# A change to a kernel

A Trainium2 kernel in raw Bass. Each change is traced through the code before it is run; then its result is given, and at the end why.

## The inputs

From the reference program:

~~~python
D_MODEL = 2048
BATCH = 1
SEQ = 256
DEPTH = 2
CHUNK = 64
MIX_A = D_MODEL
MIX_B = D_MODEL
MIX = MIX_A + MIX_B
H_A = 8
DV_A = MIX_A // H_A
DK_A = DV_A // 2
QK_A = H_A * DK_A
H_B = 8
DB = MIX_B // H_B
CONV_W = 4
LRU_C = 8.0
EPS = 1e-6
SEG_SIZES = [2 * QK_A, MIX_A, MIX_A, MIX_A, H_A, H_A, MIX_B, MIX_B]
SPLIT_AT = [int(s) for s in np.cumsum(SEG_SIZES)[:-1]]
N_IN = int(sum(SEG_SIZES))
DEPTH_2 = 4
N_MIXERS = 3
HEAD_DIM = 128
MIX_WIDTH = (3 * D_MODEL) // 4
MIX_HEADS = MIX_WIDTH // HEAD_DIM
MEM_WIDTH = D_MODEL // 4
MEM_HEADS = MEM_WIDTH // HEAD_DIM
BRANCH_WIDTH = MIX_WIDTH + MEM_WIDTH
N_MEM = 256
GMLP_GROUP = 128
Q_BLOCK = 128
DIFF_HEAD_DIM = HEAD_DIM // 2
REL_BUCKETS = 32
REL_MAX_DIST = 128
NEG = -1e30
A_IN = 2 * MIX_WIDTH + MEM_WIDTH + BRANCH_WIDTH
B_IN = 3 * MIX_WIDTH + MIX_HEADS + MEM_WIDTH + BRANCH_WIDTH
C_IN = 3 * MIX_WIDTH + MEM_WIDTH + BRANCH_WIDTH
N_A = (DEPTH_2 + 2) // 3
N_B = (DEPTH_2 + 1) // 3
N_C = DEPTH_2 // 3
def setup_inputs(seed=0):
    out = dict(first_inputs(seed))
    for name, value in second_inputs(seed + 1).items():
        if name != "x":
            out[name + "_2"] = value
    return out
def setup_inputs(seed=0):
    import zlib
    import numpy as np
    out = dict(_drawn_inputs(seed))
    spreads = {}
    factors = {'i_bias': 8.0,
     'head_norm_g': 4.263,
     'b_a': 8.0,
     'b_x': 8.0,
     'mem_norm_g_2': 8.0,
     'mem_q_norm_g_2': 8.0,
     'mem_k_norm_g_2': 8.0,
     'a_ln_g_2': 5.253,
     'a_ln_b_2': 8.0,
     'b_q_norm_g_2': 8.0,
     'b_k_norm_g_2': 8.0,
     'c_q_norm_g_2': 8.0,
     'c_k_norm_g_2': 7.994,
     'c_subln_g_2': 8.0}
    for name, (base, spread) in spreads.items():
        noise = np.random.default_rng([zlib.crc32(name.encode()), seed]).standard_normal(out[name].shape)
        drawn = base * np.exp(spread * noise) if base else spread * noise
        out[name] = __import__('jax').numpy.asarray(drawn.astype(out[name].dtype))
    for name, factor in factors.items():
        out[name] = (out[name] * factor).astype(out[name].dtype)
    return out
~~~

## The kernel

This version passes the check below. Parts that the changes do not touch are left out, as marked.

~~~python
from contextlib import ExitStack
import concourse.bass as bass
import numpy as np
from concourse import mybir
F32 = mybir.dt.float32
F32R = mybir.dt.float32r
U16 = mybir.dt.uint16
ALU = mybir.AluOpType
ACT = mybir.ActivationFunctionType
AX = mybir.AxisListType
P = 128
D = 2048
S = 256
KT = D // P
CH = 512
NB = 8
KB = KT // NB
RING = 4
LEAD = 3
FIRST = 2
MEM_AT = (0, 3, 5, 7)
TBC = 16
EPS = 1e-6
HA = 8
DV = 256
COL_QK, COL_V, COL_O, COL_ZA = 0, 2048, 4096, 6144
COL_G = 8192
COL_XB = 8208
COL_ZB = 10256
MIXW = 1536
MH = 12
NG, HG, QC, LB, LW, BA, BX, LM = 0, 16, 32, 96, 112, 176, 192, 208
NPAR = 224
NG2, FGN, MQ, MK_, BQ, BK, CQ, CK, CS = 0, 64, 80, 84, 88, 89, 90, 91, 92
NPAR2 = 93
C_ID, C_TRI, C_CAUSAL, C_BLK, C_BMUL, C_ONE = 0, 128, 384, 768, 1152, 1280
N_CONST = C_ONE + 1
def bucket_onehot():
    oh = np.zeros((32, 384), np.float32)
    first = BUCKET_FIRST
    for r in range(383):
        rel = r - 255
        n = abs(rel)
        b = n if n < 8 else 8 + sum(n >= f for f in first)
        oh[(16 if rel > 0 else 0) + b, r] = 1.0
    return oh
BUCKET_FIRST = (12, 16, 23, 32, 46, 64, 91)
# ... lines 48 to 60 left out
class Piece:
    def __init__(self, kind, *, l=0, j=0, h=0, hh=0, m=0, p=0, i=0, a=0, r=0, w=0, grp=0,
                 src=None, dst=None, ready=None, kt0=0, gain=None, rs=None, sub=0, store=None, hn=None,
                 taps=0, bias=0, g=None, two=False, cols=0, weights=None, xt=None, chunk=None, mode=None,
                 bank=None, gives=None, at=None, pt=None, ms=None, to=None, form=None, par=0, emptied=None,
                 order=None, times=None, twin=None, buf=None):
        self.kind = kind
        self.l, self.j, self.h, self.hh, self.m, self.p = l, j, h, hh, m, p
        self.i, self.a, self.r, self.w, self.grp = i, a, r, w, grp
        self.src, self.ready, self.dst, self.kt0, self.gain, self.store = src, ready, dst, kt0, gain, store
        self.rs, self.sub, self.taps, self.bias, self.to = rs, sub, taps, bias, to
        self.two, self.cols, self.weights = two, cols, weights
        self.hn, self.g, self.xt, self.chunk, self.at, self.pt, self.ms = hn, g, xt, chunk, at, pt, ms
        self.mode, self.bank, self.gives = mode, bank, gives
        self.times, self.twin, self.buf = times, twin, buf
        self.form, self.par, self.emptied, self.order = form, par, emptied, order
BANKS = {
    "tp": {"tr": "tp_lo", "t1": "tp_lo"}, "qt": {"tr": "qt_out", "t1": "qt_out"}, "rx": {"nm": "rx_out"},
    "gates_mm": {"nm": "gr_in"}, "gates_col": {"tr": "gc_out"},
    "ms": {"sc": "ms_p"}, "mo": {"nm": "mo_out", "sc": "mo_out"},
    "lgate": {"tr": "lw_out"}, "pt": {"tr": "pt_out"}, "pv": {"nm": "pv_out"}, "pvt": {"t1": "pv_out"}, "lm": {"sc": "lm_exp"},
    "sv": {"sc": "sv_out", "nm": "sv_out"}, "params": {"tr": "par_out"}, "tbias": {"nm": "tb_out"},
    "wst": {"tr": "ws_out", "t1": "ws_out"}, "ct": {"tr": "ct_out"}, "cz": {"tr": "lrz_y"},
}
EMPTIED = {"hn": "hn_out", "vt": "vt_out", "cq": "cq_x", "cx": "cx_x", "mv": "mv_out", "to": "to_out",
           "gt": "gt_out", "zb": "zb_out", "ge": "ge_x", "ox": "ox_out"}
ISSUE, JOIN, LOW = 7, 5, 2
TIMES = {"jn_hi": 2, "jn_lo": 2, "tp_pe": 2, "tp_hi": 2, "tp_lo": 2, "ge_o": 2, "ge_x": 2, "ge_y": 2, "ge_t": 2}
class Plan:
    def __init__(self):
        self.slots = []
        self.at = {}
        self.chunks = 0
        self.blocks = 0
        self.emptier = [None, None]
    def here(self):
        return len(self.slots)
    def piece(self, slot, kind, **kw):
        p = Piece(kind, **kw)
        self.at.setdefault(slot, []).append(p)
        return p
    def empty(self, n):
        self.slots += [None] * n
    def chunk(self, weights, form, src, kind, need=None, order=None, **kw):
        par = self.chunks % 2
        c = Piece("chunk", weights=weights, form=form, src=src, par=par, emptied=self.emptier[par],
                  order=order or range(NB))
        self.chunks += 1
        for i in range(NB):
            self.slots.append((c, i, self.blocks, (need or {}).get(i)))
            self.blocks += 1
        c.done = self.blocks
        e = self.piece(self.here(), kind, chunk=c, **kw)
        self.emptier[par] = (EMPTIED[kind], e)
        return e
    def pair(self, a, b, ends, need=None):
        cs = []
        for weights, form, src, kind, kw in (a, b):
            par = self.chunks % 2
            cs.append(Piece("chunk", weights=weights, form=form, src=src, par=par, emptied=self.emptier[par],
                            order=kw.pop("order", None) or range(NB)))
            self.chunks += 1
        out, start = [], 0
        for end in ends:
            for c, (_, _, _, kind, kw) in zip(cs, (a, b)):
                for i in range(start, end):
                    self.slots.append((c, i, self.blocks, (need or {}).get(i) if c is cs[0] else None))
                    self.blocks += 1
                if end == NB:
                    c.done = self.blocks
                    e = self.piece(self.here(), kind, chunk=c, **kw)
                    self.emptier[c.par] = (EMPTIED[kind], e)
                    out.append((e, self.here()))
            start = end
        return out
    def close(self):
        self.empty(max(self.at) + 1 - self.here())
        count, last, holder, used = {}, {}, {}, {}
        for s in range(self.here()):
# ... lines 140 to 143 left out
            for p in here:
                p.n = count.get(p.kind, 0)
                count[p.kind] = p.n + 1
                p.last = dict(last)
                p.used = dict(used)
                p.prev = {}
                kind = "pvt" if p.kind == "pv" and p.mode == "C" else p.kind
# ... lines 151 to 160 left out
def make_plan():
    pl = Plan()
    def tp(slot, src, ready, dst, kt0, gain):
        return pl.piece(slot, "tp", src=src, ready=ready, dst=dst, kt0=kt0, gain=gain)
    def apart(slot, src, ready, buf):
        q = pl.piece(slot, "apart", src=src, ready=ready, buf=buf)
        pl.piece(slot + ISSUE, "turn", at=q, buf=buf)
        return q
    def xbar(slot, src, ready, dst, kt0, gain, buf, join=JOIN):
        q = apart(slot, src, ready, buf)
        p = pl.piece(slot + join, "join", dst=dst, kt0=kt0, gain=gain, at=q, buf=buf)
        pl.piece(slot + join + LOW, "low", at=p, buf=buf)
        return p
    def tiles(pieces, signal="tp_lo", where=(0, 2, 4, 6)):
        if signal == "tp_lo":
            return {i + h: ("jn_lo" if p.kind == "join" else signal, p, h) for i, p in zip(where, pieces)
                    for h in range(2)}
        return {i: (signal, p) for i, p in zip(where, pieces)}
    def gate_rows(slot, two):
        pl.piece(slot, "gates_row", two=two)
        for r in range(2):
            pl.piece(slot + 2 + 2 * r, "gates_ser", two=two, r=r)
        pl.piece(slot + 6, "gates_sum", two=two)
        if two:
            pl.piece(slot + 8, "gates_exp")
# ... lines 186 to 193 left out
    for j in range(4):
        mem_tp.append(tp(FIRST + (-1, 2, 6, 9)[j], "x%d" % j, ("x_in%d" % j, 16), "y", 4 * j,
                         ("mg", 4 * j, 1)))
        pl.piece(FIRST + 4 * j - (1 if j else -1), "sq", j=j, ready=("x_in%d" % j, 16))
# ... lines 198 to 200 left out
    for i in range(4):
        keys = (("w_mem_kv_2", i, 0, 0), "tok", "y", "hn", dict(rs="m", sub=4))
        values = (("w_mem_kv_2", i, 512, 0), "tok", "y", "vt", dict(rs="m", store=("mv", i)))
        if i == 0:
            _, (hn, _) = pl.pair(values, keys, (2, 4, 6, 8), need=tiles(mem_tp))
        else:
            hn = pl.chunk(*keys[:4], **keys[4])
        pl.piece(pl.here() + 3, "qt", hn=hn, gain=("par2", MK_ + i), dst="kt", store=("mk", i))
        if i:
            pl.chunk(*values[:4], **values[4])
        pl.piece(pl.here() - (1 if i == 0 else 6), "sq", j=i, ready=("tokens_in%d" % i, 16))
        xt.append(tp(pl.here() - (1 if i == 0 else 4), "x%d" % i, ("tokens_in%d" % i, 16), "u", 4 * i,
                     ("par", NG + 4 * i, 1)))
    for l in range(2):
        base = pl.here()
        pl.piece(base + 1, "rs", dst="x")
        pl.piece(base + 5, "rxd")
        pl.piece(base + 6, "rx")
        for j in range(4):
            cq = pl.chunk(("w_in", l, COL_QK + CH * j, 0), "tok", "u", "cq", need=tiles(xt) if j == 0 else None)
            pl.piece(pl.here() + 1, "ct", to="cq", at=cq)
            for r in range(2):
                pl.piece(pl.here() + 2 + r, "conv", to="cq", r=r, l=l, taps=QC + 4 * j)
            pl.piece(pl.here() + 4, "cqs", j=j)
        pl.piece(base + 33, "gates_w", cols=16, weights=("w_in", l, COL_G))
        g = pl.piece(base + 36, "gates_mm", xt=xt[3])
        pl.piece(base + 39, "gates_in", g=g, l=l, two=True)
        gate_rows(base + 40, True)
        pl.piece(base + 47, "spread", l=l)
        pl.piece(base + 51, "gates_col", g=g, two=True)
        ya, lr = [], []
        for p in range(4):
            pl.chunk(("w_in", l, COL_V + CH * p, 0), "tok", "u", "mv")
            pl.chunk(("w_in", l, COL_O + CH * p, 0), "tok", "u", "to")
            pl.chunk(("w_in", l, COL_ZA + CH * p, 0), "tok", "u", "gt")
            s = pl.here()
            for hh in range(2):
                ms = pl.piece(s + 1 + 2 * hh, "ms", l=l, h=2 * p + hh)
                pl.piece(s + 2 + 2 * hh, "mo", ms=ms, l=l, h=2 * p + hh, hh=hh)
            mf = pl.piece(s + 5, "mf", l=l, p=p)
            gain = ("par", l * NPAR + HG + 4 * p, 1)
            ya.append(tp(s + 8, "o", ("mf_out", mf), "y", 12, gain) if p == 3 else
                      xbar(s + 8, "o", ("mf_out", mf), "y", 4 * p, gain, "m"))
        def lru_in(p):
            cx = pl.chunk(("w_in", l, COL_XB + CH * p, 0), "tok", "u", "cx")
            pl.piece(pl.here() + 1, "ct", to="cx", at=cx)
            for r in range(2):
                pl.piece(pl.here() + 2 + r, "conv", to="cx", r=r, l=l, taps=LW + 4 * p, bias=LB + 4 * p)
            c = pl.here() + 1
            c += 4 if p == 0 else 2
            for w in range(2):
                pl.piece(pl.here() + 4 + w if p == 0 else pl.here() - 2 + 2 * w, "wax", w=w)
            pl.piece(c + 1, "cvs")
            for w in range(2):
                pl.piece(c + 3 + w, "lgate", l=l, p=p, w=w)
            pl.piece(c + 5, "lru", l=l, p=p)
            pl.piece(c + 6, "lrq", l=l, p=p)
            pl.piece(c + 6, "lri", l=l, p=p)
            pl.piece(c + 7, "lra", l=l, p=p)
            pl.piece(c + 8, "lrt", l=l, p=p)
            pl.piece(c + 9, "lrs", l=l, p=p)
        def lru_gate(p):
            zb = pl.chunk(("w_in", l, COL_ZB + CH * p, 0), "tok", "u", "zb")
            pl.piece(pl.here() + 3, "cz", at=zb)
            pl.piece(pl.here() + 5, "lrz", l=l, p=p)
            lr.append(pl.piece(pl.here() + 7, "lry", l=l, p=p))
        pl.piece(pl.here() + 5, "load_wax", l=l, p=0)
        lru_in(0)
        for j in range(4):
            pl.chunk(("w_out", l, CH * j, 0), "tok", "y", "ox", j=j, store=False,
                     need=tiles(ya) if j == 0 else None)
        for p in range(4):
            if p:
                pl.piece(pl.here(), "load_wax", l=l, p=p)
                lru_in(p)
            lru_gate(p)
        h0 = pl.here()
        xt = []
        oxs = pl.pair(*((("w_out", l, CH * j, D), "tok", "y", "ox", dict(j=j, store=False)) for j in range(2)),
                      (6, 8), need=tiles(lr, "yb_lo"))
        for j in range(4):
            if j >= 2:
                ox = pl.chunk(("w_out", l, CH * j, D), "tok", "y", "ox", j=j, store=False)
                oxs.append((ox, pl.here()))
            ox, o = oxs[j]
            pl.piece(o, "sq", j=j, ready=("ox_out", ox))
            gain = ("par2", FGN + 4 * j, 1) if l else ("par", NPAR + NG + 4 * j, 1)
            xt.append(tp(o + 1, "x3", ("ox_out", ox), "u", 12, gain) if j == 3 else
                      xbar(o + 1, "x%d" % j, ("ox_out", ox), "u", 4 * j, gain, "u%d" % (j % 2)))
    pl.piece(h0 + 12, "load_fg")
    pl.piece(pl.here() + 1, "rs", dst="f")
    for j in range(4):
        fn = pl.piece(pl.here() + 2 + j, "fnorm", j=j)
        pl.piece(pl.here() + 3 + j, "sq", j=j, ready=("fn_out", fn))
    for i in range(4):
        kind = "ABCA"[i]
        w_in = {"A": ("a_w_in_2", i // 3), "B": ("b_w_in_2", 0), "C": ("c_w_in_2", 0)}[kind]
        col_mq = {"A": 2 * MIXW, "B": 3 * MIXW + MH, "C": 3 * MIXW}[kind]
        col_g = col_mq + 512
        base = pl.here()
        pl.piece(base + 1, "load_kv", i=i)
        need = tiles(xt)
        def gate(grp):
            pl.chunk(w_in + (col_g + CH * grp, 0), "tok", "u", "gt")
        def queries(col, sub, gain, dst, need=None):
            hn = pl.chunk(w_in + (col, 0), "tok", "u", "hn", need=need, rs="x", sub=sub)
            pl.piece(pl.here() + 3, "qt", hn=hn, gain=gain, dst=dst, store=None)
        def attention(mode, grp, slot):
            late = mode == "C"
            heads = []
            for step in range(6):
# ... lines 312 to 318 left out
                if step < 4:
                    h = 4 * grp + step
                    if late:
                        pl.piece(s - 2, "cb", h=h)
                    at = [pl.piece(s, "lm" if mode == "mem" else "lg", mode=mode, j=step, h=h, m=m,
                                   bank="nm" if m else "sc", i=i, gives="lg_l") for m in range(2 if late else 1)]
                    at[0].twin = at[-1]
                    for m, a in enumerate(at):
                        pl.piece(s + 1 + m, "ex", mode=mode, m=m, at=[a])
                    heads.append([at, pl.piece(s + 2, "pr", mode=mode, j=step, at=at), None])
            if late:
                pl.piece(s, "fc")
            fi = pl.piece(s + 2, "fi")
            gain = ("par2", CS, 0) if late else None
            return (tp(s + 4, "o", ("fi_out", fi), "y", 8, gain) if grp == 2 else
                    xbar(s + 3, "o", ("fi_out", fi), "y", 4 * grp, gain, "a" if kind == "A" else "b",
                         4 if grp == 3 else JOIN))
        if kind == "A":
            pl.piece(base + 3, "wst_in", a=i // 3)
            pl.piece(base + 20, "wst", a=i // 3, r=0)
            pl.piece(base + 21, "wst", a=i // 3, r=1)
            for j in range(3):
                pl.chunk(w_in + (MIXW + CH * j, 0), "tok", "u", "ge", to=("vg", j), need=need)
                pl.piece(pl.here() + 1, "lst", a=i // 3, j=j)
                need = None
            pl.piece(base + 3 + 4 * (i == 0), "rs", dst="x", times="f" if i == 0 else None)
            for j in range(3):
                pl.piece(pl.here() + 2 + 2 * j, "ln", a=i // 3, j=j)
            queries(col_mq, 4, ("par2", MQ + i, "mem"), "qt")
            gate(3)
            tm = attention("mem", 3, pl.here() - NB + 4)
            ts = []
            for grp in range(3):
                pl.chunk(w_in + (CH * grp, 0), "tok", "u", "ge", to=("ug", grp))
                gate(grp)
                sv = pl.piece(pl.here() + 1, "sv", grp=grp)
                ts.append(tp(pl.here() + 4, "o", ("sv_out", sv), "y", 8, None) if grp == 2 else
                          xbar(pl.here() + 4, "o", ("sv_out", sv), "y", 4 * grp, None, "a" if grp else "a0"))
        else:
            queries(col_mq, 4, ("par2", MQ + i, "mem"), "qt", need=need)
            pl.piece(base + 3, "rs", dst="x")
            gate(3)
            tm = attention("mem", 3, pl.here() - NB + 4)
            if kind == "B":
                pl.piece(base + 6, "rxd")
                pl.piece(base + 7, "rx")
                pl.piece(base + 6, "gates_w", cols=MH, weights=("b_w_in_2", 0, 3 * MIXW))
                g = pl.piece(base + 9, "gates_mm", xt=xt[3])
                pl.piece(base + 12, "gates_in", g=g, l=2, two=False)
                gate_rows(base + 13, False)
                pl.piece(base + 21, "gates_col", g=g, two=False)
                pl.piece(base + 21, "spread", l=2)
            ts = []
            sub, gq, gk = (4, BQ, BK) if kind == "B" else (8, CQ, CK)
            for grp in range(3):
                queries(CH * grp, sub, ("par2", gq, kind), "qt")
                queries(MIXW + CH * grp, sub, ("par2", gk), "kt")
                pl.chunk(w_in + (2 * MIXW + CH * grp, 0), "tok", "u", "vt", rs="x", store=None)
                h = pl.here()
                gate(grp)
                if kind == "B" and grp:
                    pl.piece(h - 4, "spread_in", grp=grp)
                ts.append(attention(kind, grp, h - 3 if kind == "B" else h - 4))
        need = tiles([ts[0], ts[1], tm, ts[2]])
        order = [0, 1, 2, 3, 6, 7, 4, 5]
        xt = []
        oxs = pl.pair(*((("w_out_2", i, CH * j, 0), "tok", "y", "ox", dict(j=j, store=i == 3, order=order))
                        for j in range(2)), (6, 8), need=need)
        for j in range(4):
            if j >= 2:
                ox = pl.chunk(("w_out_2", i, CH * j, 0), "tok", "y", "ox", j=j, store=i == 3)
                oxs.append((ox, pl.here()))
            ox, o = oxs[j]
            if i < 3:
                pl.piece(o, "sq", j=j, ready=("ox_out", ox))
                gain = ("par2", NG2 + 16 * (i + 1) + 4 * j, 1)
                xt.append(tp(o + 1, "x3", ("ox_out", ox), "u", 12, gain) if j == 3 else
                          xbar(o + 1, "x%d" % j, ("ox_out", ox), "u", 4 * j, gain, "u%d" % (j % 2)))
    return pl.close()
def log1p_poly(x, s, s2, acc, step, parts=(0, 1, 2)):
# ... lines 399 to 413 left out
def program(nc, A, out):
    pl = make_plan()
    V, SC_E, T, G = nc.vector, nc.scalar, nc.tensor, nc.gpsimd
    with ExitStack() as ctx:
        def sb(name, shape, dt=F32):
            return ctx.enter_context(nc.sbuf_tensor(name, shape, dt))
        def bank(name, n):
            return ctx.enter_context(nc.psum_tensor(name, [P, n, 512], F32))
        sems = {}
        def sem(name):
            if name not in sems:
                sems[name] = ctx.enter_context(nc.semaphore(name))
            return sems[name]
        RAW = sb("weights_raw", [P, RING, KB, CH])
        WH = sb("weights_hi", [P, RING, KB, CH], F32R)
        WL = sb("weights_lo", [P, RING, KB, CH], F32R)
        ACTS = {"u": (sb("u_hi", [P, KT, S], F32R), sb("u_lo", [P, KT, S], F32R)),
                "y": (sb("y_hi", [P, KT, S], F32R), sb("y_lo", [P, KT, S], F32R))}
        X = sb("x_rows", [P, 2, D])
        CST = sb("constants_sb", [P, N_CONST])
        PAR = sb("params_one", [P, 2 * NPAR])
        PAR2 = sb("params_two", [P, NPAR2])
        PARQ = sb("query_gains", [P, NPAR2])
        SM = sb("smalls", [P, 256])
        with nc.sbuf_tensor("qk_rounded", [P, 4096], F32R) as QKR:
            with nc.sbuf_tensor("work_rounded", [P, 13824], F32R) as WR:
                pass
        QKB = sb("qk_tiles", [P, 4096])
        W = sb("work", [P, 13824])
        ACC = bank("acc", 4)
        TR = bank("tr", 2)
        SCB = bank("sc", 1)
        NMB = bank("nm", 1)
        rwd = nc.dram_tensor("row_scratch", [3, MH, S], F32).ap()
        kvd = nc.dram_tensor("kv_scratch", [4, 2, P, 1024], F32).ap()
        tbd = nc.dram_tensor("bias_scratch", [MH, TBC, 384], F32).ap()
        def view(t, at, *dims):
            n = int(np.prod(dims))
            v = t[:, at:at + n]
            if len(dims) == 2:
                v = v.rearrange("p (a b) -> p a b", b=dims[1])
            if len(dims) == 3:
                v = v.rearrange("p (a b c) -> p a b c", b=dims[1], c=dims[2])
            return v
        ID = CST[:, C_ID:C_ID + P]
        ONE = CST[:, C_ONE:C_ONE + 1].to_broadcast([P, P])
        TZ = view(W, 0, 2, 512)
        XT = view(W, 0, 2, 512)
        SZ = view(W, 1024, 2, 512)
        O = view(W, 2048, 2, 512)
        JK = view(W, 3072, 512)
        VB4 = view(W, 3584, 2, 2, 257)
        TO = view(W, 4612, 2, 512)
        E = view(W, 5636, 384)
        PTM = view(W, 6020, 384)
        XP = view(W, 6404, 4, 259)
        CV = view(W, 7440, 4, 256)
        TRB = view(W, 9488, 4, 256)
        TIB = view(W, 10512, 4, 256)
        SQB = view(W, 11536, 4, 256)
        ZT = view(W, 12560, 4, 256)
        ROWS_L = view(W, 10512, 7, 256)
        RSP_L = view(W, 8464, HA, 256)
        WGR_L = view(W, 8464, KT, 16)
        QT = view(W, 3584, 4, 256)
        KTB = view(W, 4608, 4, 256)
        VB = view(W, 5632, 2, 512)
        WGR_B = view(W, 5632, KT, 16)
        WGH = ACTS["y"][0][:, 0:8].rearrange("p k (a b) -> p (k a) b", b=P)
        WGL = WGH[:, :, 64:P]
        SQ = view(W, 6656, 2, 512)
        NBUF = view(W, 7680, 2, 512)
        LBM = [view(W, 8704, 384), view(W, 12560, 384)]
        PB = [view(W, 9216, 512), view(W, 9728, 512)]
        PTB = view(W, 10240, 512)
        BT = [view(W, 10752, 256), view(W, 11008, 256)]
        BM = [view(W, 11264, 384), view(W, 11776, 384)]
        ROWS_B = view(W, 11776, 7, 256)
        RSP_B = view(W, 10752, 4, 256)
        TBV = view(W, 12560, 384)
        TBL = view(W, 12160, MH)
        OH = view(W, 12944, 384)
        LNG = view(W, 3584, MIXW)
        LNB = view(W, 5120, MIXW)
        UG = view(W, 4608, 2, 512)
        WS = view(W, 7680, MH, P)
        GX = [view(W, 9728, 512), TZ[:, 0]]
        GT = [view(W, 3072, 512), TZ[:, 1]]
        VG = view(W, 10752, 2, MIXW)
        WAX = view(QKB, 2048, 2, 4, 256)
        WXH, WXL = view(QKR, 0, 2, 4, 256), view(QKR, 2048, 2, 4, 256)
        CVH, CVL = view(WR, 12560, 4, 256), view(WR, 8464, 4, 256)
        FG = view(QKB, 0, D)
        MK = view(QKB, 2048, 4, 256)
        MV = view(QKB, 3072, 2, 512)
        WT = view(QKB, 0, MH, P)
        BSR = view(QKB, 1536, P)
        BST = view(QKB, 1664, MH)
        DG = view(W, 5636, 2, P)
        DG_B = view(W, 9216, 2, P)
        RB = sb("rms_rows", [P, S])
        MGT = sb("mem_gains", [P, 16])
        MGR = view(W, 640, P)
        DECAY = sb("lru_decay", [P, 2, 16])
        APART = {"u0": (W, 8464, 9488), "u1": (W, 10512, 11536), "q": (W, 4612, 12560), "m": (W, 10512, 11536),
                 "a": (W, 6656, 7680), "a0": (W, 8704, 5632), "b": (QKB, 0, 1024)}
        def halves(buf):
            t, a, _ = APART[buf]
            return t[:, a:a + 1024].bitcast(U16)
        def turned(buf):
            t, _, b = APART[buf]
            return t[:, b:b + 1024].bitcast(U16).rearrange("p (b k) -> p b k", k=P)
        def joined(buf):
            t, a, _ = APART[buf]
            return view(t, a, 4, S)
        at = [0]
        def small(n):
            at[0] += n
            return SM[:, at[0] - n:at[0]]
        SSQ = small(8)
        MS = small(2)
        RSTD = {"x": small(2), "m": small(2), "f": small(2)}
        HALF = {"x": small(2), "m": small(2), "f": small(2)}
        SS = small(16)
        PWH = small(16)
        TW = small(16)
        DEN = small(4)
        R4 = small(4)
        R2 = small(4)
        ST_FLAT = small(36)
        ST = ST_FLAT[:, 0:24].rearrange("p (a b) -> p a b", b=6)
        MVS = small(8).rearrange("p (a b) -> p a b", b=2)
        VV = small(4)
        PW4 = small(4)
        SC4 = small(4)
        GC = small(32)
        NMX = small(4)
        SMX = small(4)
        RRS = [small(4), small(4)]
        NLAM = small(1)
        LAMS = small(2)
        MH_ = small(16)
        GB = small(6)
        def wait(eng, name, p):
            if isinstance(p, Piece):
                p = (p.n + 1) * TIMES.get(name, 1)
            if p:
                eng.wait_ge(sem(name), p)
        def ref(eng, r):
            if r is not None and len(r) == 3:
                half(eng, r[0], r[1], r[2])
            elif r is not None:
                wait(eng, r[0], r[1])
        def half(eng, name, p, h):
            eng.wait_ge(sem(name), 2 * p.n + h + 1)
        block = ctx.enter_context(nc.Block())
        def gate_cols(w, raw, cols):
            if cols == MH:
                return w[:, :, 0:MH], raw[:, :, 0:MH]
            return (w[:, :, 0:64].rearrange("p k (g c) -> p k g c", c=32)[:, :, :, 0:HA],
                    raw.rearrange("p k (g c) -> p k g c", c=HA))
        def w_rows(weights, row0, rows, cols):
            name, l, col = weights
            return A[name][l][row0:row0 + rows, col:col + cols]
        def done(p):
            return p.chunk.done
        def param(gain, k):
            if gain[0] == "mg":
                return MGT[:, gain[1] + k:gain[1] + k + 1]
            if gain[0] == "par":
                return PAR[:, gain[1] + k:gain[1] + k + 1]
            c = gain[1] + (k if gain[2] == 1 else 0)
            return PAR2[:, c:c + 1]
        def acc(p):
            return ACC[:, 2 * p.chunk.par:2 * p.chunk.par + 2, :]
        @block.sync
        def _(sp):
# ... lines 591 to 618 left out
        def _(pool):
            G.memset(MH_, -0.5).then_inc(sem("pool_const"), 1)
            pool.wait_ge(sem("x_in1"), 16)
            PR = view(W, 0, 5, P)
# ... lines 623 to 647 left out
            LAMB = view(W, 1024, 256)
# ... lines 649 to 655 left out
            def bias_in(h):
                for a in range(P // TBC):
                    pool.dma_start(BT[h % 2][TBC * a:TBC * a + TBC],
                                   bass.AP(tensor=tbd.tensor, offset=h * TBC * 384 + P - 1 - TBC * a,
                                           ap=[[383, TBC], [1, 256]])).then_inc(sem("bt_in%d" % (h % 2)), 16)
            def spread_in(l, h, dst, heads):
                pool.dma_start(dst, bass.AP(tensor=rwd.tensor, offset=(l * MH + h) * S, ap=[[0, P], [S, heads], [1, S]])
                               ).then_inc(sem("rw_in"), 16)
            def power(src, dst, ready, p, gives, extra=None):
                wait(pool, ready, p)
                G.tensor_tensor(dst, src, MH_[:, 0:src.shape[1]], ALU.pow).then_inc(sem(gives), 1)
            for n in range(pl.here()):
                for p in pl.at[n]:
# ... lines 669 to 671 left out
                    elif k == "hn":
                        power(SS[:, 0:2 * p.sub], PWH[:, 0:2 * p.sub], "hn_ss", p, "hn_pw")
                    elif k == "mf":
                        power(VV, PW4, "mf_v", p, "mf_pw")
                    elif k == "lst" and p.j == 2:
# ... lines 677 to 695 left out
                    elif k == "load_x":
                        wait(pool, "tp_pe", p.last["tp"])
                        wait(pool, "sq_out", p.last["sq"])
                        cs = slice(CH * p.j, CH * p.j + CH)
# ... lines 700 to 716 left out
                    elif k == "spread_in":
                        wait(pool, "lg_l", p.last["lg"])
                        spread_in(2, 4 * p.grp, RSP_B, 4)
                    elif k == "load_wax":
                        wait(pool, "ms_pe", p.last["ms"])
# ... lines 722 to 737 left out
                    elif k == "wst_in":
                        wait(pool, "ox_out", p.last.get("ox"))
                        wait(pool, "jn_lo", p.last.get("low"))
                        pool.dma_start(WS, A["a_w_s_2"][p.a].rearrange("h t s -> t h s")).then_inc(sem("ws_in"), 16)
                        wait(pool, "fn_out", 4)
# ... lines 743 to 757 left out
        def stored(p):
            n_ = 0
            for q in ("qt", "vt"):
                r = p.last.get(q)
                while r is not None:
                    n_ += bool(r.store)
                    r = r.last.get(q)
            return n_
        @block.scalar
        def _(act):
            def split_first(h):
                act.wait_ge(sem("loaded0" if h else "loaded_first"), 16)
                SC_E.activation(WH[:, 0, h], RAW[:, 0, h], ACT.Copy).then_inc(sem("hi_done" if h else "hi_first"), 1)
            def split(b):
                act.wait_ge(sem("loaded%d" % (b % RING)), 16 * (b // RING + 1))
                if b >= RING:
                    act.wait_ge(sem("mm_done"), b - RING + 1)
                SC_E.activation(WH[:, b % RING], RAW[:, b % RING], ACT.Copy).then_inc(sem("hi_done"), 1)
            steps = [0]
            def step(ins):
                steps[0] += 1
                ins.then_inc(sem("act_step"), 1)
                act.wait_ge(sem("act_step"), steps[0])
            def tanh(dst, src, **kw):
                return SC_E.activation(dst, src, ACT.Tanh, **kw)
# ... lines 783 to 785 left out
            for n in range(pl.here()):
# ... lines 787 to 792 left out
                for p in pl.at[n]:
# ... lines 794 to 813 left out
                    elif k == "apart":
# ... lines 815 to 821 left out
                        else:
                            wait(act, "jn_lo", last.get(("low", p.buf)))
                        for t in range(2):
                            src = (XT[:, t] if p.src == "xt" else O[:, t] if p.src == "o" else
# ... lines 826 to 829 left out
                    elif k == "join":
# ... lines 831 to 839 left out
                        for h in range(2):
# ... lines 841 to 848 left out
                            i.then_inc(sem("jn_hi"), 1)
                    elif k == "tp":
                        if p.n == 0:
                            act.wait_ge(sem("mg_out"), 1)
# ... lines 853 to 875 left out
                    elif k == "qt":
                        wait(act, "qt_pe", p)
                        wait(act, "lg_pe", last.get("lg"))
                        wait(act, "lm_pe", last.get("lm"))
                        if p.store or p.dst == "kt":
                            wait(act, "kv_st", 16 * stored(p))
                        dst = QT if p.dst == "qt" else KTB
# ... lines 883 to 887 left out
                        i.then_inc(sem("qt_out"), 1)
                        if p.store:
                            wait(act, "qt_out", p)
                            act.dma_start(kvd[p.store[1], 0], view(W, 4608, 1024)).then_inc(sem("kv_st"), 16)
                    elif k == "vt":
                        act.wait_ge(sem("mm_done"), done(p))
# ... lines 894 to 898 left out
                        i.then_inc(sem("vt_out"), 1)
                        if p.store:
                            wait(act, "vt_out", p)
                            act.dma_start(kvd[p.store[1], 1], view(W, 5632, 1024)).then_inc(sem("kv_st"), 16)
                    elif k == "tbias":
                        act.wait_ge(sem("tb_pe"), 1)
# ... lines 905 to 934 left out
                    elif k == "gates_row":
                        R = ROWS_L if p.two else ROWS_B
# ... lines 937 to 957 left out
                        act.wait_ge(sem("mm_done"), done(p))
                        wait(act, "rs_hr", last["rs"])
                        wait(act, "gt_out", last.get("gt"))
                        wait(act, "ge_o", last.get("ge"))
                        wait(act, "ct_pe", last.get("ct"))
                        wait(act, "cz_pe", last.get("cz"))
                        for t in range(2):
                            i = tanh(TZ[:, t], acc(p)[:, t], scale=HALF["x"][:, t:t + 1])
                        i.then_inc(sem("gt_t"), 1)
                    elif k == "ms":
                        wait(act, "ms_arg", p)
                        wait(act, "gc_out", last["gates_col"])
                        SC_E.activation(E[:, 0:256], E[:, 0:256], ACT.Exp, scale=-1.0, bias=GC[:, p.h:p.h + 1])
                        SC_E.activation(E[:, 256:384], E[:, 256:384], ACT.Exp, scale=-1.0,
                                        bias=GC[:, 8 + p.h:9 + p.h]).then_inc(sem("ms_exp"), 1)
                    elif k == "wax":
                        act.wait_ge(sem("wax_in"), 32 * (p.n // 2 + 1))
                        wait(act, "ms_pe", last["ms"])
                        wait(act, "lw_pe", last.get("lgate"))
                        SC_E.activation(WXH[:, p.w], WAX[:, p.w], ACT.Copy).then_inc(sem("wx_hi"), 1)
                    elif k == "cvs":
                        wait(act, "cx_c", last["cx"])
                        wait(act, "yb_lo", last.get("lry"))
                        if p.n == 0:
                            act.wait_ge(sem("tb_st"), 16)
                        SC_E.activation(CVH, CV, ACT.Copy).then_inc(sem("cv_hi"), 1)
                    elif k == "lgate":
                        wait(act, "lw_pe", p)
                        wait(act, "ms_arg", last["ms"])
                        wait(act, "lr_out", last.get("lrs"))
                        dst = TIB if p.w else TRB
                        c = p.l * NPAR + (BX if p.w else BA) + 4 * p.p
                        for f in range(4):
                            i = tanh(dst[:, f], TR[:, f // 2, (f % 2) * 256:(f % 2) * 256 + 256], scale=0.5,
                                     bias=PAR[:, c + f:c + f + 1])
                        i.then_inc(sem("lw_out"), 1)
                    elif k == "lru":
                        wait(act, "lw_out", last["lgate"])
                        wait(act, "lrz_y", last.get("lrz"))
                        c = p.l * NPAR + LM + 4 * p.p
                        for f in range(4):
                            i = tanh(SQB[:, f], TRB[:, f], scale=PAR[:, c + f:c + f + 1], bias=PAR[:, c + f:c + f + 1])
                        i.then_inc(sem("lr_th"), 1)
                        for f in range(4):
                            d = DECAY[:, p.l, 4 * p.p + f:4 * p.p + f + 1]
                            i = SC_E.activation(TRB[:, f], TRB[:, f], ACT.Exp, scale=d, bias=d)
                        i.then_inc(sem("lr_a"), 1)
                    elif k == "lrq":
                        wait(act, "lr_th", p)
                        SC_E.activation(SQB, SQB, ACT.Sqrt).then_inc(sem("lr_sq"), 1)
                    elif k == "lrz":
                        wait(act, "cz_pe", p)
                        wait(act, "lw_pe", last["lgate"])
                        wait(act, "yb_lo", last.get("lry"))
                        for j in range(2):
                            i = tanh(ZT[:, 2 * j:2 * j + 2], TR[:, j].rearrange("p (a b) -> p a b", b=256), scale=0.5)
                        i.then_inc(sem("lrz_t"), 1)
                    elif k == "lry":
                        wait(act, "lrz_y", last["lrz"])
                        wait(act, "mm_done", p.used.get("y"))
                        SC_E.activation(ACTS["y"][0][:, 4 * p.p:4 * p.p + 4], ZT, ACT.Copy).then_inc(sem("yb_hi"), 1)
# ... lines 1019 to 1035 left out
                    elif k == "ge":
# ... lines 1037 to 1046 left out
                        for t in range(2):
                            act.wait_ge(sem("ge_y"), 2 * p.n + t + 1)
                            tanh(GT[t], GT[t], scale=0.7978845608028654 * 0.044715).then_inc(sem("ge_t"), 1)
                    elif k == "ox" and p.store:
                        cs = slice(CH * p.j, CH * p.j + CH)
                        rows = out[0].rearrange("(t p) d -> p t d", p=P)[:, :, cs]
# ... lines 1053 to 1062 left out
        def _(dve):
            steps = [0]
            def step(ins):
                steps[0] += 1
                ins.then_inc(sem("dve_step"), 1)
                dve.wait_ge(sem("dve_step"), steps[0])
            def split_first(h):
                dve.wait_ge(sem("hi_done" if h else "hi_first"), 1)
                V.tensor_tensor(WL[:, 0, h], RAW[:, 0, h], WH[:, 0, h].bitcast(F32),
                                ALU.subtract).then_inc(sem("lo_done" if h else "lo_first"), 1)
            def split(b):
                dve.wait_ge(sem("hi_done"), b + 1)
                V.tensor_tensor(WL[:, b % RING], RAW[:, b % RING], WH[:, b % RING].bitcast(F32),
                                ALU.subtract).then_inc(sem("lo_done"), 1)
            def stt(dst, a, scalar, b, op0, op1):
                return V.scalar_tensor_tensor(out=dst, in0=a, scalar=scalar, in1=b, op0=op0, op1=op1)
            for n in range(pl.here()):
# ... lines 1080 to 1085 left out
                for p in pl.at[n]:
# ... lines 1087 to 1091 left out
                    elif k == "params":
# ... lines 1093 to 1096 left out
                        PL = PAR[:].rearrange("p (l c) -> p l c", l=2)
# ... lines 1098 to 1101 left out
                        LAMB = view(W, 1024, 4, 64)
# ... lines 1103 to 1110 left out
                    elif k == "params_log":
                        PL = PAR[:].rearrange("p (l c) -> p l c", l=2)
# ... lines 1113 to 1121 left out
                        V.tensor_scalar(NLAM, NLAM, -LAM_INIT, None, ALU.add).then_inc(sem("par_all"), 1)
                    elif k == "tp":
                        hi, lo = ACTS[p.dst]
                        for j in range(4):
# ... lines 1126 to 1135 left out
                            if j % 2:
                                i.then_inc(sem("tp_lo"), 1)
                    elif k == "low":
                        p = p.at
                        hi, lo = ACTS[p.dst]
                        x = joined(p.buf)
                        for h in range(2):
                            half(dve, "jn_hi", p, h)
                            for e in range(2):
# ... lines 1145 to 1148 left out
                                else:
                                    i = stt(lo[:, p.kt0 + j], x[:, j], param(p.gain, j), hf, ALU.mult, ALU.subtract)
                            i.then_inc(sem("jn_lo"), 1)
                    elif k == "rs":
                        wait(dve, "sq_out", last["sq"])
# ... lines 1154 to 1222 left out
                    elif k == "gates_in":
                        wait(dve, "gm_pe", p.g)
                        wait(dve, "rx_out", last["rx"])
                        R = ROWS_L if p.two else ROWS_B
# ... lines 1227 to 1244 left out
                    elif k == "gates_row":
                        R = ROWS_L if p.two else ROWS_B
# ... lines 1247 to 1251 left out
                    elif k == "gates_ser":
                        R = ROWS_L if p.two else ROWS_B
# ... lines 1254 to 1256 left out
                    elif k == "gates_sum":
                        R = ROWS_L if p.two else ROWS_B
# ... lines 1259 to 1285 left out
                                        ).then_inc(sem("ms_arg"), 1)
# ... lines 1287 to 1290 left out
                    elif k == "mo":
                        wait(dve, "mo_pe", p)
                        wait(dve, "to_out", last["to"])
                        if p.hh == 0:
                            wait(dve, "tp_pe", last.get("tp"))
                            wait(dve, "half_in", last.get("apart"))
                        for t, ps in enumerate((NMB, SCB)):
# ... lines 1298 to 1300 left out
                        i.then_inc(sem("mo_out"), 1)
                    elif k == "mf":
                        wait(dve, "mo_out", last["mo"])
                        wait(dve, "gc_out", last["gates_col"])
# ... lines 1305 to 1325 left out
                        for t in range(2):
                            i = stt(O[:, t], O[:, t], HALF["x"][:, t:t + 1], SZ[:, t], ALU.mult, ALU.mult)
                        i.then_inc(sem("mf_out"), 1)
                    elif k == "wax":
                        wait(dve, "wx_hi", p)
# ... lines 1331 to 1356 left out
                    elif k == "lry":
                        wait(dve, "yb_hi", p)
                        V.tensor_tensor(ACTS["y"][1][:, 4 * p.p:4 * p.p + 4], ZT,
                                        ACTS["y"][0][:, 4 * p.p:4 * p.p + 4].bitcast(F32), ALU.subtract).then_inc(sem("yb_lo"), 1)
                    elif k == "ox":
                        end = done(p) == pl.blocks
                        if end:
# ... lines 1364 to 1374 left out
                    elif k == "fnorm":
                        dve.wait_ge(sem("fg_in"), 16)
                        wait(dve, "rs_hr", last["rs"])
                        wait(dve, "tp_pe", last["tp"])
                        wait(dve, "half_in", last["apart"])
                        cs = slice(CH * p.j, CH * p.j + CH)
# ... lines 1381 to 1411 left out
                    elif k == "pr":
                        q = p.at[-1]
                        wait(dve, q.kind + "_exp", q)
                        RR = RRS[p.j % 2]
# ... lines 1416 to 1424 left out
                    elif k == "pv":
                        wait(dve, "pv_pe", p)
                        wait(dve, "pt_r", p.ms)
                        if p.j == 0:
                            wait(dve, "tp_pe", last.get("tp"))
                            wait(dve, "half_in", last.get("apart"))
                        for t in range(2):
# ... lines 1432 to 1479 left out
                    elif k == "wst":
# ... lines 1481 to 1487 left out
                        i.then_inc(sem("ws_out"), 1)
                    elif k == "sv":
                        wait(dve, "sv_pe", p)
                        wait(dve, "tp_pe", last.get("tp"))
                        wait(dve, "half_in", last.get("apart"))
                        wait(dve, "ge_o", last["ge"])
                        for t, ps in enumerate((SCB, NMB)):
                            i = V.tensor_tensor(O[:, t].rearrange("p (a b) -> p a b", b=P),
                                                ps[:, 0].rearrange("p (a b) -> p a b", b=P),
                                                BST[:, 4 * p.grp:4 * p.grp + 4].unsqueeze(2).to_broadcast([P, 4, P]), ALU.add)
                        step(i)
                        step(stt(O, O, 0.5, UG, ALU.mult, ALU.mult))
                        wait(dve, "gt_out", last["gt"])
                        for t in range(2):
                            i = stt(O[:, t], O[:, t], HALF["x"][:, t:t + 1], SZ[:, t], ALU.mult, ALU.mult)
                        i.then_inc(sem("sv_out"), 1)
        @block.tensor
        def _(pe):
            def split3(dst, hi_l, lo_l, hi_r, lo_r, start, stop, **kw):
                T.matmul(dst, hi_l, hi_r, start=start, stop=False, **kw)
                T.matmul(dst, hi_l, lo_r, start=False, stop=False, **kw)
                return T.matmul(dst, lo_l, hi_r, start=False, stop=stop, **kw)
            def warm(count):
                for _ in range(count):
                    T.matmul(SCB[:, 0, 0:P], ID, ID, start=True, stop=True)
            for n in range(pl.here()):
                slot = pl.slots[n]
                if slot:
                    c, i, b, need = slot
                    if i == 0:
                        ref(pe, c.emptied)
                    ref(pe, need)
                    if b == 0:
                        pe.wait_ge(sem("lo_first"), 1)
# ... lines 1522 to 1524 left out
                    if b == pl.blocks - 1:
                        for q in range(2):
                            for t in range(KB):
                                kt = c.order[i] * KB + t
                                cs = slice(q * P, q * P + P)
                                m = split3(ACC[:, 2 * c.par + q], hi[:, kt, cs], lo[:, kt, cs], WH[:, b % RING, t],
                                           WL[:, b % RING, t], False, t == KB - 1)
                            if q == 0:
                                m.then_inc(sem("row_done"), 1)
# ... lines 1534 to 1549 left out
                for p in pl.at[n]:
# ... lines 1551 to 1558 left out
                    elif k == "params":
                        pe.wait_ge(sem("par_in"), 16 * N_PAR_DMA)
                        PR = view(W, 0, 5, P)
# ... lines 1562 to 1628 left out
                    elif k == "mo":
# ... lines 1630 to 1632 left out
                        T.matmul(SCB[:, 0, 0:257], PTM[:, 128:256], VB4[:, 0, p.hh], start=True, stop=False)
                        T.matmul(SCB[:, 0, 0:257], PTM[:, 256:384], VB4[:, 1, p.hh], start=False, stop=True).then_inc(sem("mo_pe"), 1)
                    elif k == "lgate":
                        wait(pe, "cv_lo", last["cvs"])
# ... lines 1637 to 1706 left out
HEAD = 128
LAM_INIT = 0.8 - 0.6 * float(np.exp(-0.3 * 2))
N_PAR_DMA = 26
_INS = ["x", "norm_g", "w_in", "i_bias", "f_bias", "qk_conv", "head_norm_g", "lru_conv_w", "lru_conv_b", "w_a",
# ... lines 1711 to 1714 left out
def kernel(**inputs):
# ... lines 1716 to 1722 left out
    for name, a in given.items():
        arrays[f"in_{name}_dram"] = a
        args[name] = nc.dram_tensor(f"in_{name}_dram", a.shape, mybir.dt.from_np(a.dtype), kind="ExternalInput").ap()
    out = nc.dram_tensor("out_dram", (1, S, D), F32, kind="ExternalOutput").ap()
# ... lines 1727 to 1730 left out
~~~

## The check

Each version is built for the chip and then run in the instruction-level simulator with its race detector on. The run must end, and the outputs must be finite and agree with the reference within bounds. A version can fail by a data race, a semaphore race, a deadlock, NaN or inf, wrong values, a read of memory that it has not written, or a refusal by the build. The simulator fills memory that was never written with NaN and refuses most reads of bytes that still belong to an earlier tile.

## Change 1, to the kernel above

~~~diff
--- before.py
+++ after.py
@@ -239,8 +239,7 @@
                 pl.piece(s + 2 + 2 * hh, "mo", ms=ms, l=l, h=2 * p + hh, hh=hh)
             mf = pl.piece(s + 5, "mf", l=l, p=p)
             gain = ("par", l * NPAR + HG + 4 * p, 1)
-            ya.append(tp(s + 8, "o", ("mf_out", mf), "y", 12, gain) if p == 3 else
-                      xbar(s + 8, "o", ("mf_out", mf), "y", 4 * p, gain, "m"))
+            ya.append(xbar(s + 8, "o", ("mf_out", mf), "y", 4 * p, gain, "m"))
         def lru_in(p):
             cx = pl.chunk(("w_in", l, COL_XB + CH * p, 0), "tok", "u", "cx")
             pl.piece(pl.here() + 1, "ct", to="cx", at=cx)
@@ -266,9 +265,10 @@
             lr.append(pl.piece(pl.here() + 7, "lry", l=l, p=p))
         pl.piece(pl.here() + 5, "load_wax", l=l, p=0)
         lru_in(0)
-        for j in range(4):
-            pl.chunk(("w_out", l, CH * j, 0), "tok", "y", "ox", j=j, store=False,
-                     need=tiles(ya) if j == 0 else None)
+        pl.pair(*((("w_out", l, CH * j, 0), "tok", "y", "ox", dict(j=j, store=False)) for j in range(2)), (6, 8),
+                need=tiles(ya))
+        for j in range(2, 4):
+            pl.chunk(("w_out", l, CH * j, 0), "tok", "y", "ox", j=j, store=False)
         for p in range(4):
             if p:
                 pl.piece(pl.here(), "load_wax", l=l, p=p)
@@ -352,8 +352,8 @@
                 pl.chunk(w_in + (CH * grp, 0), "tok", "u", "ge", to=("ug", grp))
                 gate(grp)
                 sv = pl.piece(pl.here() + 1, "sv", grp=grp)
-                ts.append(tp(pl.here() + 4, "o", ("sv_out", sv), "y", 8, None) if grp == 2 else
-                          xbar(pl.here() + 4, "o", ("sv_out", sv), "y", 4 * grp, None, "a" if grp else "a0"))
+                ts.append(xbar(pl.here() + (2 if grp == 2 else 4), "o", ("sv_out", sv), "y", 4 * grp, None,
+                               "a" if grp == 1 else "a0"))
         else:
             queries(col_mq, 4, ("par2", MQ + i, "mem"), "qt", need=need)
             pl.piece(base + 3, "rs", dst="x")
@@ -985,6 +985,7 @@
                         wait(act, "lw_pe", p)
                         wait(act, "ms_arg", last["ms"])
                         wait(act, "lr_out", last.get("lrs"))
+                        wait(act, "jn_lo", last["low"])
                         dst = TIB if p.w else TRB
                         c = p.l * NPAR + (BX if p.w else BA) + 4 * p.p
                         for f in range(4):
~~~

### Trace

1. Hunks in order.
(a) In the layer loop, `ya` for p=3 changes from `tp` (TR banks, TensorE) to `xbar` with buffer "m" = W 10512..11536 (halves, then joined) and 11536..12560 (turned), signals `half_in`, `jn_hi`, `jn_lo`.
(b) The first two w_out chunks become a `pair` with ends (6, 8) and `need=tiles(ya)`. Chunks 2 and 3 stay plain.
(c) In kind A, the grp 2 `tp` becomes `xbar` at here+2 with "a0" = W 8704..9728 and 5632..6656.
(d) ACT `lgate` gains `wait(act, "jn_lo", last["low"])`.

2. Slots for (a). Let s be the end of the p=3 gt chunk. `apart` lands at s+8, `join` at s+13, and both `turn` and `low` at s+15. `lru_in(0)` is appended from s: cx blocks s..s+7, ct s+9, conv s+10 and s+11. Then c = s+8+1+4 = s+13, which gives wax s+12 and s+13, cvs s+14, lgate s+16 and s+17, lru s+18, lrq and lri s+19.

3. Does anything write "m" bytes between s+8 and s+15? XP is 6404..7440, CV 7440..8464, CVL 8464..9488, CVH 12560 up, and TRB ends at 10512, where "m" starts. The transposed area ends at 12560, where CVH starts. TIB (10512) and SQB (11536) are the only lru views on it, and their first printed writers are lgate w=1 at s+17 and lru at s+18. The conv bodies are left out. By ranges, no printed writer intrudes.

4. Is TIB written while DVE `low` still reads `joined("m")`? `low` for p=3 sits at s+15 and lgate at s+16 and s+17, so `last["low"]` names this very low. `wait` turns it into (n+1)*2 through TIMES["jn_lo"]=2, and `low` increments once per h, twice in all. The wait therefore needs both halves. It comes before the tanh writes on ACT, and it closes the hazard.

5. SQB is written by lru, also on ACT, over the turned data that `join` read. DVE `low` waits `jn_hi` by halves, and `jn_lo` follows it. lgate's wait on `jn_lo` thus orders the join's completion before the SQB write. For p=1..3 the same value is already met.

6. Can the new wait form a cycle? DVE reaches `low` at s+15 needing `jn_hi` from ACT s+13. That needs the transpose, whose turn is in sync slot s+15 after the halves of s+8. No printed instruction on that path waits for lgate. With ring 4, loads up to s+15 need TensorE up to about s+7, and those blocks need only the older joins. The turn body is left out, but its spacing is the one that p=0..2 use. No cycle appears.

7. The pair in (b): a blocks 0..5 at s+8..s+13, b 0..5 at s+14..s+19, a 6,7 at s+20,21, b 6,7 at s+22,23. `tiles(ya)` maps i=0,2,4,6 to the four joins, each with h=0 and 1. All `ya` are now join pieces, so "jn_lo" is the right name for each. Blocks 6 and 7 need p=3 halves 0 and 1; low is at s+15, five slots before s+20. b carries no need of its own, but each of its ranges follows a's same range on TensorE, so the waits cover it.

8. Accumulators: a takes the gt parity and b the cx parity. b begins at s+14 and waits at i==0 for the cx emptier at s+8. a's `ox` is at s+22 and b's at s+24. Chunk j=2 begins at s+24 on a's parity with a's `ox` as `emptied`. Interleaved groups lie in different ACC banks (2*par and 2*par+1), so neither clears the other's written bits. The pair is still 16 slots, so later slots do not move.

9. The y writes: `lry` waits `mm_done` on `p.used.get("y")`. Its first instance is at s+55, after every y block of these four chunks (ending s+40). The computation of `used` is partly left out, but the last y block is the same as before the change.

10. O reuse: the p=3 source is now read by apart instead of TensorE. The next O writers, `mo` (hh==0), `pv` (j==0) and `sv`, wait on both `tp_pe` and `half_in` of the last apart. The apart is therefore covered when the tp disappears. `fnorm` uses `last["tp"]`, which is still the x3 tp of layer 1.

11. Slots for (c). Let h be the end of gate(3). grp 0: sv h+17, apart h+20, low h+27. grp 1: apart h+36, low h+43, buffer "a". grp 2: sv h+49, apart h+50, join h+55, turn and low h+57. The expression `"a" if grp == 1 else "a0"` leaves grp 0 and 1 as before. The dst kt is 4*2 = 8, as before.

12. Is a0 free at h+50? The waits before apart are partly left out. `sv_out` of grp 2, which apart needs as ready, comes from DVE after grp 0's low and after an explicit `step` wait. The Trainium skill (tensor engine) calls the VectorE queue strict FIFO. The turned area's earlier reader, join grp 0, was on ACT, and its jn_hi fed that low. In h+50..h+57, UG is 4608..5632, GX[0] starts at 9728, GT[0] is 3072..3584 and VG starts at 10752, so none overlaps.

13. Needs for w_out_2: `tiles([ts0, ts1, tm, ts2])`, with order position 6 -> tile group 4, which is kt 8, grp 2's. The pair starts at h+48 and position 6 is at h+60, after low at h+57. The sync queue, to reach its turn, needs TensorE only to about h+49, and those blocks need ts0. No deadlock.

14. Who writes a0 next? "u0" (8464..10512) overlaps joined a0. Its apart is at h+63 and waits `ox_out` for j=0. That ox needs `mm_done` of a chunk whose blocks 6,7 waited for this `jn_lo`, so the chain low -> TensorE -> DVE ox -> ACT apart closes it.

15. WGR_B at 5632 overlaps the turned a0, with a Pool DMA at base+6 = h+86. The waits of `gates_w` are left out. Its slot follows rs at base+3, whose inputs come after every ox; the rs body is left out too. `wst_in` of i=3 waits `ox_out` and `jn_lo` explicitly. QT and KTB (3584..5632) do not touch it.

16. Element types and shapes match existing xbar calls: the source is O, the gain None was already used with "a0", and the "m" gain has the same form with 4*3 = 12. Transposes still go through the same `turn` kind, so the skill's warning on two transposing streams gains no new case from these lines.

17. Weighing: no fault was followed to a failure. The riskiest new access is lgate's TIB write over the p=3 joined rows, closed by `wait(act, "jn_lo", last["low"])`. The remaining doubt lies in unseen conv, apart and gates_w waits. The forecast is a pass.

Verdict before the run: it passes the check (chance of passing: 88 in 100).

### Result

The version passed the check. It also gave the right result on a Trainium2 chip.

## Why change 1 passed

A near version failed with a data race:

~~~text
RaceCondition: Single-core race (core 0)
WRITE(work) without proper synchronization with prior op READ(work) which is DVE instruction #597, but this WRITE is only synchronized with DVE instructions through #595.
Prior Instruction I-9621 : DVE TensorScalarPtr wait:S[jn_hi]>=7 out=[dt.float32r@y_lo_set+3072:[[4096, 128], [1, 256]]] in=[dt.float32@work_set+10512:[[13824, 128], [1, 256]], dt.float32@params_one_set+28:[[448, 128], [1, 1]], dt.float32@y_hi_set+3072:[[4096, 128], [1, 256]]] op0=AluOpType.mult reverse0=False op1=AluOpType.subtract reverse1=False apply_transpose=False is_tensor_scalar_addr=False is_scalar_tensor_tensor=True is_tensor_tensor_scan=False negate_second_output=False 
[cut]
~~~

From that version to this one:

~~~diff
--- before.py
+++ after.py
@@ -986,4 +986,5 @@
                         wait(act, "ms_arg", last["ms"])
                         wait(act, "lr_out", last.get("lrs"))
+                        wait(act, "jn_lo", last["low"])
                         dst = TIB if p.w else TRB
                         c = p.l * NPAR + (BX if p.w else BA) + 4 * p.p
~~~

The tightest place is the `xbar` that now also carries p=3 through buffer "m". DVE `low` reads `joined("m")`, work columns 10512 to 11536, at slot s+15, where s is the slot after the last gt block. `lgate` w=1 writes `TIB`, which starts at the same column 10512, on ACT at s+17. The line `wait(act, "jn_lo", last["low"])` orders them. `TIMES` gives "jn_lo" a factor of 2, so for the fourth low (n=3) the wait needs 8, meaning both halves are finished.

The near version lacks only this line. Its message names a DVE read of `work_set+10512` with output `y_lo_set+3072` (kt 12, so p=3) and `jn_hi>=7`, which is 2*3+0+1. That is the first half of this low in the first layer. The write's instruction is cut from the message; likely it is the `lgate` w=1 tanh into `TIB`.

The message says the write was ordered only through DVE #595, short of #597. `lgate` already waited for `lw_pe`, and TensorE waits for `cv_lo` from `cvs` at s+14, one slot before low. Likely that is the order which fell short. The deciding rule is in the message: a write must be synchronized with the prior read on another engine.

The trace in hindsight. The forecast was right. Step 4 decided it: it asked whether `TIB` is written while `low` still reads the "m" rows, and closed the question with the added wait, the exact line missing from the near version. Step 5 extended the same wait to `SQB`. Steps 3, 6, 9, 12, 13 and 15, among others, rested partly on left-out bodies, such as conv, turn, `used`, the waits before apart, `gates_w` and rs. The passing run settles those doubts for the simulator, and the stated chip run gave the right result.

To carry over. When a data path is moved onto a shared work buffer in place of its own route, list every later view on the same columns and check that its first write waits for the last read. A wait that reaches the reader's engine one piece earlier does not cover that read.
